# A change to a kernel

A Trainium2 kernel in raw Bass. Each change is traced through the code before it is run; then its result is given, and at the end why.

## The inputs

From the reference program:

~~~python
D_MODEL = 1024
BATCH = 1
SEQ = 1024
DEPTH = 1
DEC_BATCH = 8
DEC_SEQ = 4
PAST_LEN = 2048
PAGE_SIZE = 128
D_MIX = D_MODEL
D_SSM = D_MIX // 2
D_DIFF = D_MIX - D_SSM
P_SSM = 64
H_SSM = D_SSM // P_SSM
N_STATE = 128
SSM_GROUPS = 2
HEADS_PER_GROUP = H_SSM // SSM_GROUPS
CONV_W = 4
CONV_DIM = D_SSM + 2 * SSM_GROUPS * N_STATE
SSD_CHUNK = 128
DH_DIFF = 64
H_DIFF = D_DIFF // (2 * DH_DIFF)
Q_BLOCK = 128
N_BUCKETS = 32
REL_MAX_DIST = 128
N_KEYS = 128
N_EXPERTS = N_KEYS * N_KEYS
PEER_HEADS = 8
PEER_TOPK = 16
D_KEY = 256
PEER_BLOCK = 128
PLE_DIM = 256
IN_COLS = D_SSM + CONV_DIM + H_SSM + 3 * D_DIFF
SPLIT_AT = (D_SSM, D_SSM + CONV_DIM, D_SSM + CONV_DIM + H_SSM,
            D_SSM + CONV_DIM + H_SSM + D_DIFF, D_SSM + CONV_DIM + H_SSM + 2 * D_DIFF)
NEG_INF = -1e30
RMS_EPS = 1e-6
kernel_name = 'hybrid_ssd_diffattn_peer_step'
~~~

The reference program's inputs, by name, type and shape:

~~~text
x_prompt: float32 [1, 1024, 1024]
x_sample: float32 [8, 4, 1024]
cache_k: float32 [1, 160, 128, 4, 2, 64]
cache_v: float32 [1, 160, 128, 4, 128]
state_ssm: float32 [1, 8, 8, 64, 128]
state_conv: float32 [1, 8, 3, 1024]
page_table: int32 [8, 16]
p_prompt: float32 [1, 1, 1024, 256]
p_sample: float32 [1, 8, 4, 256]
g_mix: float32 [1, 1024]
w_in: float32 [1, 1024, 3080]
conv_w: float32 [1, 4, 1024]
conv_b: float32 [1, 1024]
dt_bias: float32 [1, 8]
a_log: float32 [1, 8]
d_skip: float32 [1, 8]
g_ssm_norm: float32 [1, 512]
lam_q1: float32 [1, 64]
lam_k1: float32 [1, 64]
lam_q2: float32 [1, 64]
lam_k2: float32 [1, 64]
g_diff_norm: float32 [1, 128]
rel_bias: float32 [32, 4]
w_out: float32 [1, 1024, 1024]
g_ffn: float32 [1, 1024]
w_query: float32 [1, 1024, 2048]
sub_keys: float32 [1, 2, 128, 128]
expert_u: float32 [1, 16384, 1024]
expert_v: float32 [1, 16384, 1024]
w_ple: float32 [1, 256, 1024]
w_ple_gate: float32 [1, 1024, 1024]
g_ple: float32 [1, 1024]
g_final: float32 [1024]
~~~

## The kernel

This version passes the check below. Parts that the changes do not touch are left out, as marked.

~~~python
import math
from contextlib import ExitStack
import concourse.bass as bass
from concourse import mybir
F32 = mybir.dt.float32
I32 = mybir.dt.int32
U32 = mybir.dt.uint32
ALU = mybir.AluOpType
ACT = mybir.ActivationFunctionType
AX_X = mybir.AxisListType.X
ds = bass.ds
P = 128
# ... lines 13 to 39 left out
PH, TOPK = 8, 16
# ... lines 41 to 89 left out
def project(nc, t, mid):
# ... lines 91 to 96 left out
    for c, (name, _) in enumerate(CHUNKS):
# ... lines 98 to 106 left out
        UNITS.append((c, name, "few", 0, 0))
# ... lines 108 to 129 left out
    with ExitStack() as ctx:
# ... lines 131 to 150 left out
        few = st.sb("few", [P, 2, P])
# ... lines 152 to 272 left out
        def unit(pe, n):
# ... lines 274 to 288 left out
            elif kind == "few":
# ... lines 290 to 314 left out
            else:
                taken(pe, unit_of("q", "few", 0))
# ... lines 317 to 463 left out
        def take_vector(dve, v, n):
# ... lines 465 to 468 left out
            if kind == "few":
# ... lines 470 to 474 left out
                elif name == "k":
                    v.did(dve.tensor_copy(few_qk[:, 1, :], bank[n % 2][:, 0:P]))
                    ins = dve.tensor_copy(few[:, slot, :], bank[n % 2][:, 0:P])
                else:
                    ins = dve.tensor_copy(few[:, slot, :], bank[n % 2][:, 0:P])
# ... lines 480 to 638 left out
        def few_tensor(pe, at):
# ... lines 640 to 683 left out
        def few_scalar(act, at):
            if at == 2:
                act.wait_ge(f_abs, 1)
                act.activation(f_ea[:], f_ea[:], ACT.Exp).then_inc(f_log, 1)
                act.wait_ge(f_log, 1)
                act.activation(f_ln[:], f_ea[:], ACT.Ln, bias=one[0:DEC]).then_inc(f_log, 1)
            elif at == 4:
                act.wait_ge(f_conv, 1)
                act.activation(f_xc, f_xw[:, 0, :], ACT.Silu).then_inc(f_act, 1)
                act.wait_ge(f_z_in, 32)
                act.activation(f_z, f_z, ACT.Silu).then_inc(f_gated, 1)
            elif at == 6:
                act.wait_ge(f_acs_up, 1)
                act.activation(f_dec[:], f_dec[:], ACT.Exp).then_inc(f_decays, 1)
                act.activation(f_eac[:], f_acs[:], ACT.Exp).then_inc(f_decays, 1)
                act.activation(f_et.rearrange("p b h -> p (b h)"), q_sm[:, 2 * HS:2 * HS + DEC_B * HS],
                               ACT.Exp).then_inc(f_decays, 1)
                act.wait_ge(f_less, 1)
                act.activation(f_el, f_el, ACT.Exp).then_inc(f_grown, 1)
            elif at == 7:
                act.wait_ge(f_turned, 1)
                act.activation(f_bcT, q_bc, ACT.Copy).then_inc(f_bc, 1)
            elif at == 10:
                act.wait_ge(f_y_up, 1)
                for i in range(G):
                    part = slice(i * HALF, (i + 1) * HALF)
                    act.activation(f_sq[:, part], f_y[:, part], ACT.Square, accum_out=f_ss[:, i:i + 1]).then_inc(f_squared, 1)
                act.wait_ge(f_squared, G)
                root(act, f_rs[:], f_ss[:], HALF, eps[0:DEC]).then_inc(f_rooted, 1)
# ... lines 713 to 716 left out
        def few_vector(dve, v, at):
# ... lines 718 to 796 left out
        with nc.Block() as block:
# ... lines 798 to 835 left out
            def _(pool):
                def rows_out(n):
# ... lines 838 to 842 left out
                    for q in range(4):
                        pool.dma_start(dst[at:at + DEC, c0 + q * P:c0 + (q + 1) * P],
                                       few[q * DEC:(q + 1) * DEC, slot, :]).then_inc(few_out[slot], 16)
# ... lines 846 to 853 left out
                for n in range(N):
# ... lines 855 to 857 left out
                    if kind == "few" and name != "q":
# ... lines 859 to 871 left out
                    if at is not None and at[1] == 3 and at[0]:
# ... lines 873 to 888 left out
            def _(act):
# ... lines 890 to 902 left out
                for n in range(N):
# ... lines 904 to 913 left out
                    if r is not None:
# ... lines 915 to 917 left out
                    elif UNITS[n][1:3] in (("x1", "few"), ("x0", "few")):
# ... lines 919 to 923 left out
                    if ssd_phase(n) is not None:
                        ssd_scalar(act, *ssd_phase(n))
                    if n >= FEW:
                        few_scalar(act, n - FEW)
                    if n == unit_of("k", "few", 0):
# ... lines 929 to 934 left out
            def _(dve):
# ... lines 936 to 949 left out
                for n in range(N):
# ... lines 951 to 955 left out
                    if n >= FEW + 8:
                        few_vector(dve, v, n - FEW)
                    take_vector(dve, v, n)
                    r = block_row(n)
                    if r is not None:
# ... lines 961 to 967 left out
                    if ssd_phase(n) is not None:
# ... lines 969 to 971 left out
                    if FEW <= n < FEW + 8:
                        few_vector(dve, v, n - FEW)
                few_vector(dve, v, N - FEW)
            @block.tensor
            def _(pe):
                pe.wait_ge(zeroed, 6)
                sum_tensor(pe, 0)
                for n in range(N):
# ... lines 980 to 990 left out
                    if ssd_phase(n) is not None:
# ... lines 992 to 996 left out
def lambdas(act, dve, v, lq, prod, sums, lam, ready, back):
    if dve is not None:
# ... lines 999 to 1447 left out
def experts(nc, t):
# ... lines 1449 to 1455 left out
    PAIRS = PH // 2
    TILES = NT
    LAST = NT - 1
    FULL = 4
# ... lines 1460 to 1462 left out
    FIRST_ROW = [GRP * min(k, FULL) for k in range(TILES)] + [GRP * FULL + 1]
    FIRST_U = [SLOTS * min(k, FULL) for k in range(TILES)] + [SLOTS * FULL + QUADS]
    BLOCKS = N_EXP // P
    BURST = 3
    ORDER = [2, 3, 1] + list(range(FULL, LAST))
    SMALL = VH - P * 2
    SMALL_RING = RING * 2 * D // SMALL
    def is_full(k):
        return k < FULL or k == LAST
    def tile_of(c):
        return next(k for k in range(TILES) if c < FIRST_CALL[k + 1])
    def place_of(c):
# ... lines 1475 to 1478 left out
        elif k < FULL or k == LAST:
            slot, size = (c - FIRST_CALL[1 if k < FULL else LAST]) % RING, 2 * D
        else:
            slot, size = (c - FIRST_CALL[FULL]) % SMALL_RING, SMALL
        return slot + (0 if is_full(k) else RING), slot * size, size
    def row_of(k, j):
        at = k - FULL
# ... lines 1486 to 1494 left out
    with ExitStack() as ctx:
# ... lines 1496 to 1548 left out
        (h_in, xT_a, xT_v, mT_a, mT_v, m_turned, h_parked, m_parked, mT_parked, m_in, aT_in, mT_in, h_dots, h_taken) = (
            st.sem(n) for n in ("h_in", "xT_a", "xT_v", "mT_a", "mT_v", "m_turned", "h_parked", "m_parked", "mT_parked",
                                "m_in", "aT_in", "mT_in", "h_dots", "h_taken"))
# ... lines 1552 to 1561 left out
        (turned, projected, h1_ready, squared, rooted, inverted, m_ready, scored, ranked,
         negated, grown, v_done, divided) = (
            st.sem(n) for n in (
                "turned", "projected", "h1_ready", "squared", "rooted", "inverted",
                "m_ready", "scored", "ranked", "negated", "grown", "v_done", "divided"))
        (few_in, few_turned, few_taken, few_projected, few_h1, few_squared, few_rooted, few_inverted, few_m, parked, few_scored,
         few_ranked, few_negated, few_grown, few_gates, few_idx, back_in) = (
            st.sem(n) for n in (
                "few_in", "few_turned", "few_taken", "few_projected", "few_h1", "few_squared", "few_rooted", "few_inverted",
                "few_m", "parked", "few_scored", "few_ranked", "few_negated", "few_grown", "few_gates",
# ... lines 1572 to 1605 left out
        def pause(steps):
            return (None for _ in range(steps))
        def quarter(j):
            return slice(j * SUB, (j + 1) * SUB)
        def groups_of(k):
            return GRP if k < FULL else 1 if k == LAST else 0
        def full_pair(q):
            return q if q < FIRST_PAIR[FULL] else q - FIRST_PAIR[LAST] + FIRST_PAIR[FULL]
        def after(*parts):
            for part in parts:
                yield from part
# ... lines 1617 to 1628 left out
        def h_row(c):
# ... lines 1630 to 1632 left out
            at = PLACES[c][1] + (0 if k - FULL < 2 else end - first - SUB)
# ... lines 1634 to 1649 left out
        def first_tensor(pe):
# ... lines 1651 to 1661 left out
            turn(pe, m).then_inc(m_turned, 1)
# ... lines 1663 to 1677 left out
        def first_scalar(act):
# ... lines 1679 to 1684 left out
            act.wait_ge(m_turned, 1)
            act.activation(aT[:, 0:4, :].rearrange("p k q -> p (k q)"), pt[0][:], ACT.Copy).then_inc(mT_a, 1)
            few_take(act, 1)
        def first_vector(dve):
# ... lines 1689 to 1696 left out
            dve.wait_ge(m_turned, 1)
# ... lines 1698 to 1712 left out
            dve.wait_ge(rooted, a + 1)
            dve.reciprocal(rs[:], rs[:]).then_inc(inverted, 1)
            dve.wait_ge(inverted, a + 1)
            dve.scalar_tensor_tensor(out=mix_of(a), in0=h1[:], scalar=rs[:], in1=g[:], op0=ALU.mult,
                                     op1=ALU.mult).then_inc(m_ready, 1)
        def ahead_sync(sp):
            def mix_load(a):
                k = ORDER[a - 1]
                if a == 1:
                    sp.wait_ge(copied, GRP)
                elif a > 2:
                    sp.wait_ge(m_turned, a - 1)
                    sp.wait_ge(m_parked, 16 * parked_m(a - 2))
                sp.dma_start(mix_of(a), t["mix"][k * P:(k + 1) * P, :]).then_inc(mix_in[(a + 1) % 2], 16)
            def h_load(a):
                k = ORDER[a - 1]
                if a == 1:
                    sp.wait_ge(seeded, 1)
                else:
                    sp.wait_ge(h_parked, 16 * (a - 1))
                    sp.wait_ge(m_ready, a)
                sp.dma_start(h1[:], t["x_all"][k * P:(k + 1) * P, :]).then_inc(h_in, 16)
            mix_load(1)
            mix_load(2)
            h_load(1)
# ... lines 1738 to 1743 stand in the diff
                if k < FULL:
                    sp.dma_start(t["park_m"][rows_k, :], mix_of(a)).then_inc(m_parked, 16)
                if a + 1 < LAST:
                    h_load(a + 1)
                sp.wait_ge(mT_a, a + 1)
                sp.wait_ge(mT_v, a + 1)
                if k >= FULL:
                    dst = t["park_mT"].rearrange("p (c q) -> p c q", q=4 * P)[:, :, (k - FULL) * P:(k - FULL + 1) * P]
                    sp.dma_start(dst, mT).then_inc(mT_parked, 16)
                elif k > 1:
                    sp.dma_start(t["park_aT"][(k - 2) * P:(k - 1) * P, :], mT.rearrange("p c q -> p (c q)")).then_inc(
                        mT_parked, 16)
                if a + 2 < LAST:
                    mix_load(a + 2)
        def parked_m(a):
            return sum(1 for k in ORDER[:a] if k < FULL)
        def parked_mT(a):
            return sum(1 for k in ORDER[:a] if k > 1)
        def ahead_tensor(pe):
            yield from pause(2)
            for a in range(1, LAST + 1):
                if a < LAST:
# ... lines 1766 to 1772 stand in the diff
                        pe.wait_ge(xT_v, a + 1)
                    else:
                        pe.wait_ge(h1_ready, 2 * a)
                    pe.wait_ge(m_ready, a)
                    turn(pe, mix_of(a - 1)).then_inc(m_turned, 1)
# ... lines 1778 to 1784 stand in the diff
                    pe.wait_ge(mT_a, a)
                    pe.wait_ge(mT_v, a)
                else:
                    pe.wait_ge(xT_a, a + 1)
                    pe.wait_ge(xT_v, a + 1)
                yield from out_project(pe, a, BURST)
                yield from pause(2)
# ... lines 1792 to 1802 stand in the diff
                    if ORDER[a - 2] == 1:
                        yield from pause(13)
                if a == LAST:
                    return
                yield from pause(8)
                square_scalar(act, a)
# ... lines 1809 to 1822 stand in the diff
                    if ORDER[a - 2] == 1:
                        yield from pause(13)
                if a == LAST:
                    return
                yield from pause(4)
                add_vector(dve, a, 0)
                yield from pause(3)
                add_vector(dve, a, 1)
                yield
        def take_turned(eng, a):
            eng.wait_ge(m_turned, a)
            if a > 2:
# ... lines 1835 to 1842 stand in the diff
                pe.wait_ge(aT_in, 16 * (k - 1))
            else:
                pe.wait_ge(mT_in, 16)
            pe.wait_ge(rows_a, FIRST_ROW[k])
            pe.wait_ge(rows_v, FIRST_ROW[k])
            done = 0
            for n in range(4):
                for c in range(KT):
                    if k == 1:
                        tokens_T = mT[:, c, :]
                    elif k < FULL:
                        tokens_T = aT[:, c, :]
                    else:
                        tokens_T = mT4[:, c, (k - FULL) * P:(k - FULL + 1) * P]
                    mm = pe.matmul(pk[n][:].rearrange("p j n -> p (j n)"), tokens_T, w2[:, c, n * 512:(n + 1) * 512],
                                   start=(c == 0), stop=(c == KT - 1))
                    if c == KT - 1:
                        mm.then_inc(scored, 1)
                    done += 1
                    if done % burst == 0:
                        yield from pause(every)
        def look_tensor(pe, k):
            if k == 1:
                yield from ahead_tensor(pe)
# ... lines 1867 to 1880 stand in the diff
                act.activation(gate_f[:, h, :], best[:, h, :], ACT.Exp, bias=neg[:, h:h + 1],
                               accum_out=total[:, h:h + 1]).then_inc(grown, 1)
                if h % 2:
                    yield
            yield from pause(4)
            act.wait_ge(divided, k)
            flat = gate_f[:].rearrange("p h k -> p (h k)")
            for j in range(GRP):
                for q in range(GRP):
                    act.activation(gate_cur[k % 2][quarter(q), j:SLOTS:GRP], flat[quarter(j), q:SLOTS:GRP], ACT.Copy).then_inc(gates_out, 1)
                    if q % 2:
                        yield
        def look_vector(dve, k, v):
            if k > 1:
                yield from pause(20)
            for n in range(PAIRS):
                dve.wait_ge(scored, 4 * k + n + 1)
                yield from search(dve, n, v, pk[n], ranked, PAIRS * k + n + 1, k - 1 if n == 0 else 0)
                if k > 1:
                    yield from pause(3)
            dve.tensor_scalar(neg[:], best[:, :, 0], -1.0, None, ALU.mult).then_inc(negated, 1)
            for j in range(GRP):
                for q in range(GRP):
                    dve.tensor_copy(idx_cur[k % 2][quarter(q), j:SLOTS:GRP],
                                    idx_f[quarter(j), q:SLOTS:GRP]).then_inc(idx_ready, 1)
                    if q % 2:
                        yield
            dve.wait_ge(grown, PH * k)
            v.step(dve.reciprocal(total[:], total[:]))
            dve.tensor_tensor(gate_f[:], gate_f[:], wide(total[:], [P, PH, TOPK]), ALU.mult).then_inc(divided, 1)
        def dense_tensor(pe):
# ... lines 1912 to 1928 left out
        def dense_scalar(act):
            step, lag = 0, 2
            for b in range(BLOCKS):
                at = (KT * (b + 1) - 1) // BURST + lag
                yield from pause(at - step)
                step = at
                act.wait_ge(h_dots, b + 1)
                if b >= 2:
                    act.wait_ge(h_out[b % 2], 16 * (b // 2))
                act.activation(h_buf[b % 2], pt[b % 2][:], ACT.Gelu).then_inc(h_taken, 1)
        def block_load(sp, b):
            if b >= 3:
                sp.wait_ge(h_dots, b - 2)
            sp.dma_start(block_buf[b % 3], t["uT"][b * P:(b + 1) * P, :].rearrange("p (c e) -> p c e", e=P)).then_inc(
                block_in[b % 3], 16)
        def block_store(sp, b):
            sp.wait_ge(h_taken, b + 1)
            dst = bass.AP(t["expert_vh"].tensor, b * P * VH, [[VH, P], [V_AT + D, 2], [1, V_AT]])
            sp.dma_start(dst, h_buf[b % 2].rearrange("p (a q) -> p a q", q=V_AT)).then_inc(h_out[b % 2], 16)
        def stored_out(sp, k):
            sp.wait_ge(out_v, k)
            sp.wait_ge(out_a, k)
            sp.dma_start(t["h2"][(k - 1) * P:k * P, :], work[:]).then_inc(stored, 16)
        def tokens_load(sp, k):
            sp.wait_ge(mT_parked, 16 * (LAST - 2))
            sp.wait_ge(projected, 2 * LAST)
            if k > 2:
# ... lines 1956 to 1966 stand in the diff
            sp.wait_ge(m_ready, LAST)
            if k > 1:
                sp.wait_ge(seeded, k)
            sp.dma_start(h1[:], t["park_h"][(k - 1) * P:k * P, :]).then_inc(h_in, 16)
        def search(dve, n, v, s, ranked, rank, freed):
            for j in range(4):
                v.did(dve.max(top[:, j, 0:8], s[:, j, :]))
            yield
            v.settle()
            for j in range(4):
                v.did(dve.match_replace(s_less[:, j, :], top[:, j, 0:8], s[:, j, :], NEG))
            yield
            v.settle()
            for j in range(4):
                v.did(dve.max(top[:, j, 8:16], s_less[:, j, :]))
            yield
            for j in range(4):
                v.did(dve.max_index(top_i[:, j, 0:8], top[:, j, 0:8], s[:, j, :]))
            yield
            v.settle()
            for j in range(4):
                v.did(dve.max_index(top_i[:, j, 8:16], top[:, j, 8:16], s_less[:, j, :]))
            yield
            for h in range(2):
                v.did(dve.tensor_tensor(cand[:, h], wide(top[:, 2 * h, :], [P, TOPK, TOPK]),
# ... lines 1992 to 2005 left out
            dve.max(best[:, 2 * n + 1, 8:16], cand_less[:, 1, :]).then_inc(ranked, 1)
            yield
            v.settle()
            dve.wait_ge(ranked, rank)
# ... lines 2010 to 2043 left out
                mm = pe.transpose(few_bank[:, c, :], m_few[:, c * P:(c + 1) * P], ident[0:DEC, 0:DEC])
            mm.then_inc(few_turned, 1)
        def few_take(act, k):
            act.wait_ge(few_turned, k + 1)
            act.activation(few_T[:], few_bank, ACT.Copy).then_inc(few_taken, 1)
        def few_project(pe):
            pe.wait_ge(few_taken, 1)
            for c in range(KT):
                for q in range(GRP):
                    mm = pe.matmul(acc[0][quarter(q), 0:D // GRP], few_T[:, c, :], wo[:, c, q * (D // GRP):(q + 1) * (D // GRP)],
                                   start=(c == 0), stop=(c == KT - 1), tile_position=(0, q * SUB))
            mm.then_inc(few_projected, 1)
        def few_add(dve):
            dve.wait_ge(few_projected, 1)
            for q in range(GRP):
                part = h1_few[:, q * (D // GRP):(q + 1) * (D // GRP)]
                dve.tensor_tensor(part, part, acc[0][quarter(q), 0:D // GRP], ALU.add).then_inc(few_h1, 1)
        def few_square(act):
            act.wait_ge(few_h1, GRP)
            act.activation(sq_few, h1_few, ACT.Square, accum_out=few_ssq).then_inc(few_squared, 1)
            act.wait_ge(few_squared, 1)
            root(act, few_rs, few_ssq, D, eps[0:DEC]).then_inc(few_rooted, 1)
        def few_norm(dve):
            dve.wait_ge(few_rooted, 1)
            dve.reciprocal(few_rs, few_rs).then_inc(few_inverted, 1)
            dve.wait_ge(few_inverted, 1)
# ... lines 2070 to 2076 stand in the diff
                                   w2[:, c, q * 512:(q + 1) * 512], start=(c == 0), stop=(c == KT - 1),
                                   tile_position=(0, q * SUB))
                if c == KT - 1:
# ... lines 2080 to 2100 stand in the diff
            for h in range(2):
                act.activation(flat[:, h, :], best[:, h, :], ACT.Exp, bias=neg[:, h:h + 1],
                               accum_out=total[:, h:h + 1]).then_inc(few_grown, 1)
        def first_found(dve, v, n):
            v.settle()
            dve.tensor_scalar(neg[:, 2 * n:2 * n + 2], best[:, 2 * n:2 * n + 2, 0], -1.0, None, ALU.mult).then_inc(negated0, 1)
            at, end = n * QUADS, (n + 1) * QUADS
            for j in range(GRP):
                for q in range(GRP):
                    dve.tensor_copy(idx_cur[0][quarter(q), at + j:end:GRP], idx_f[quarter(j), at + q:end:GRP]).then_inc(
                        idx0, 1)
                if j % 2:
                    yield
        def first_divide(dve, v, n):
            two = slice(2 * n, 2 * n + 2)
            dve.wait_ge(grown0, 2 * (n + 1))
            v.step(dve.reciprocal(total[:, two], total[:, two]))
            dve.tensor_tensor(gate_f[:, two], gate_f[:, two], wide(total[:, two], [P, 2, TOPK]), ALU.mult).then_inc(
                divided0, 1)
        def first_grow(act, n):
            act.wait_ge(ranked, n + 1)
            act.wait_ge(negated0, n + 1)
            for h in range(2 * n, 2 * n + 2):
                act.activation(gate_f[:, h, :], best[:, h, :], ACT.Exp, bias=neg[:, h:h + 1],
                               accum_out=total[:, h:h + 1]).then_inc(grown0, 1)
        def first_gates(act, n):
            act.wait_ge(divided0, n + 1)
            flat = gate_f[:].rearrange("p h k -> p (h k)")
            at, end = n * QUADS, (n + 1) * QUADS
            for j in range(GRP):
                for q in range(GRP):
                    act.activation(gate_cur[0][quarter(q), at + j:end:GRP], flat[quarter(j), at + q:end:GRP],
                                   ACT.Copy).then_inc(gates0, 1)
                yield
        def rest_vector(dve, v):
            for n in range(1, PAIRS):
                dve.wait_ge(scored, n + 1)
                for step, _ in enumerate(search(dve, n, v, pk[n], ranked, n + 1, 0)):
                    if n >= 2 and step == 6:
                        first_divide(dve, v, n - 1)
# ... lines 2141 to 2147 stand in the diff
                first_grow(act, n)
# ... lines 2149 to 2155 stand in the diff
        def fold_out(eng, c):
            if c in (1, 3):
                eng.wait_ge(fold_taken[1], c // 2 + 1)
            else:
                eng.wait_ge(fold_taken[0], c // 2 + 1 if c < 4 else c - 1)
        def fold_queries(pe, first, last):
            for c in range(first, last):
                if c % 4 == 0:
                    pe.wait_ge(wq_in[c // 4], 16)
                if c == 0:
                    pe.wait_ge(keys_in, 32)
                elif c == 1:
                    pe.wait_ge(few_h1, GRP)
                else:
                    fold_out(pe, c - 2)
                if c == 5:
                    pe.wait_ge(few_taken, 2)
                for j in range(KT):
                    mm = pe.matmul(fold_bank(c)[j // 4][:, j % 4 * P:(j % 4 + 1) * P] if c % 2 else fold_bank(c)[j // 4][:, j % 4, :],
                                   wqT[:, c, j * P:(j + 1) * P], keysT[:, c % 2, :], start=True, stop=True)
                mm.then_inc(folded, 1)
        def fold_take(eng, copy, half, cs):
            for c in cs:
                eng.wait_ge(folded, c + 1)
                cols = slice(c * KEYS, (c + 1) * KEYS)
# ... lines 2181 to 2292 left out
        def end_tensor(pe, j):
# ... lines 2294 to 2307 left out
            yield from pause(5)
# ... lines 2309 to 2334 left out
            yield from pause(SLOT - 16)
        def end_scalar(act, begun, closed):
            if begun is not None:
# ... lines 2338 to 2345 left out
            if closed is not None:
# ... lines 2347 to 2355 left out
            yield from pause(4)
            if begun is not None:
# ... lines 2358 to 2362 left out
            yield from pause(4)
            if closed is not None:
# ... lines 2365 to 2367 left out
                act.wait_ge(e_squared, j + 2 if begun is not None else j + 1)
# ... lines 2369 to 2373 left out
            yield from pause(SLOT - 8)
        def end_vector(dve, begun, closed):
            yield from pause(6)
            if closed is not None:
# ... lines 2378 to 2388 left out
            yield from pause(1 if closed is not None else 3)
            if begun is not None:
# ... lines 2391 to 2396 left out
            yield from pause(5)
            if closed is not None:
# ... lines 2399 to 2409 left out
            yield from pause(SLOT - 14)
# ... lines 2411 to 2472 left out
            dve.wait_ge(e_rooted2, LAST + 1)
            dve.reciprocal(rs2[j], rs2[j]).then_inc(e_inverted2, 1)
            dve.wait_ge(e_inverted2, LAST + 1)
            dve.wait_ge(few_g2_in, 16 * GRP)
            dve.scalar_tensor_tensor(out=few_y, in0=h3_few, scalar=rs2[j], in1=few_g2, op0=ALU.mult, op1=ALU.mult).then_inc(
                y_up, 1)
        def ends(part, eng, k):
            yield from pause(4)
            if k == LAST - 1:
                for j in range(LAST - 1):
                    yield from part(eng, j, j - 1 if j else None)
            else:
                yield from part(eng, LAST - 1, LAST - 2)
                yield from part(eng, None, LAST - 1)
        def ends_tensor(pe, k):
            yield from pause(4)
            for j in range(LAST - 1) if k == LAST - 1 else (LAST - 1,):
                yield from end_tensor(pe, j)
        def scale_gate(act):
            act.wait_ge(gate_in, 32)
            act.wait_ge(g1_in, 16)
            act.activation(same_token.rearrange("p (q t) -> p q t", q=GRP), pick_row[:].unsqueeze(1).to_broadcast([P, GRP, SUB]),
                           ACT.Copy).then_inc(same_up, 1)
            for c in range(KT):
                act.activation(wg[:, c, :], wg[:, c, :], ACT.Copy, scale=g1[:, c:c + 1]).then_inc(scaled_in, 1)
# ... lines 2498 to 2504 stand in the diff
            def _(sp):
                sp.dma_start(m[:], t["mix"][0:P, :]).then_inc(mix_in[1], 16)
                sp.dma_start(h1[:], t["x_all"][0:P, :]).then_inc(h_in, 16)
                sp.dma_start(m_few, t["mix"][SEQ:SEQ + DEC, :]).then_inc(few_in, 16)
                sp.dma_start(h1_few, t["x_all"][SEQ:SEQ + DEC, :]).then_inc(few_in, 16)
                sp.dma_start(g[:], spread(t["g_ffn"])).then_inc(g_in, 16)
                for c in range(2):
                    sp.dma_start(keysT[:, c, :], t["keysT"][:, c, :]).then_inc(keys_in, 16)
                sp.wait_ge(wo_in, 16 * KT)
                for n in range(4):
                    src = t["w_queryT"][4 * n * P:4 * (n + 1) * P, :].rearrange("(c p) d -> p c d", p=P)
                    sp.dma_start(wqT[:, 4 * n:4 * n + 4, :], src).then_inc(wq_in[n], 16)
                sp.dma_start(pick_row[:], t["pick_row"]).then_inc(consts, 16)
                sp.wait_ge(few_h1, GRP)
                sp.dma_start(t["park"][0:DEC, :], h1_few).then_inc(parked, 16)
                sp.wait_ge(few_m, 1)
                sp.dma_start(t["park"][DEC:2 * DEC, :], m_few).then_inc(parked, 16)
                ahead_sync(sp)
                rows_load(sp, 1)
                tokens_load(sp, 2)
                sp.wait_ge(mT_parked, 16 * (LAST - 2))
                sp.wait_ge(projected, 2 * LAST)
                sp.dma_start(mT4.rearrange("p c q -> p (c q)"), t["park_mT"]).then_inc(mT_in, 16)
                for b in range(3):
                    block_load(sp, b)
                starts = {(k - 1) * SLOTS * BURST // KT: k for k in range(1, FULL)}
# ... lines 2531 to 2539 left out
                for k in range(FULL, LAST):
# ... lines 2541 to 2561 left out
            def _(pool):
                pool.iota(iota_i, pattern=[[1, TOPK]], base=0, channel_multiplier=0).then_inc(iota_up, 1)
                fold_out(pool, 2 * PH - 1)
                for k in range(TILES):
# ... lines 2566 to 2569 left out
                    for i in range(TILE_CALLS[k]):
# ... lines 2571 to 2573 left out
                        if c == FIRST_CALL[1] + RING - 1:
                            pool.wait_ge(m_parked, 16 * (FULL - 1))
                            pool.wait_ge(mT_parked, 16 * (LAST - 2))
                            pool.wait_ge(m_turned, LAST)
                        if c == FIRST_CALL[FULL]:
                            for n in range(2):
                                pool.wait_ge(h_out[n], 16 * BLOCKS // 2)
                        if freed_by(c) is not None:
                            pool.wait_ge(v_used, freed_by(c) // PAIR + 1)
                        slot, at, _ = PLACES[c]
                        index = bass.IndirectOffsetOnAxis((idx_cur[k % 2] if k < LAST else idx_few)[:, i:i + 1], 0)
                        if is_full(k):
                            pool.indirect_dma_start(ring_flat[:, at:at + 2 * D], None, t["expert_uv"], index).then_inc(
                                came[slot], 16)
                        else:
                            first, end = row_of(k, i % GRP)
                            pool.indirect_dma_start(ring_flat[:, at:at + end - first], None, t["expert_vh"], index,
                                                    element_offset=first).then_inc(came[slot], 16)
            @block.scalar
            def _(act):
                act.dma_start(ident[:], t["ident"]).then_inc(ident_in, 16)
                for k in range(KT):
                    act.dma_start(wo[:, k, :], t["w_out"][k * P:(k + 1) * P, :]).then_inc(wo_in, 16)
                act.wait_ge(set_up, 2)
                first_scalar(act)
                fold_take(act, lambda out, src: act.activation(out, src, ACT.Copy), 0, range(4, 2 * PH))
                first_grow(act, 0)
                for j in range(GRP):
                    rows_scalar(act, 0, j)
                for _ in first_gates(act, 0):
                    pass
                act.wait_ge(consts, 16)
                dense = dense_scalar(act)
                for k in range(TILES):
                    if k == 0:
                        sides = [ahead_scalar(act), after(rest_scalar(act), look_scalar(act, 1))]
# ... lines 2610 to 2616 stand in the diff
                    else:
                        act.wait_ge(few_gates, 1)
                    for q in range(FIRST_PAIR[k], end):
                        i = (q - FIRST_PAIR[k]) * PAIR
                        if is_full(k):
                            f = full_pair(q)
                            half = f % HALVES
                            if k == 0 and i % QUADS == 0:
                                act.wait_ge(gates0, GRP * GRP * (i // QUADS + 1))
                            act.wait_ge(u_used, PAIR * (f + 1))
                            act.activation(act_out[:, half, :], dots[:, half, :], ACT.Gelu).then_inc(gelu_done, 1)
                            act.wait_ge(gelu_done, f + 1)
                            for p in range(PAIR):
                                act.activation(coef[:, half, p:p + 1], act_out[:, half, p:p + 1], ACT.Copy,
                                               scale=(gate_cur[k % 2] if k < LAST else gate_few)[:, i + p:i + p + 1]).then_inc(coef_ready, 1)
                            if q >= HALVES:
                                act.wait_ge(v_used, q + 1 - HALVES)
                            act.wait_ge(coef_ready, PAIR * (f + 1))
                            for p in range(PAIR):
                                ins = act.activation(diag[:, q % HALVES, p, :], pick_row[:], ACT.Copy, scale=coef[:, half, p:p + 1])
                            ins.then_inc(diag_ready, 1)
                        for _ in range(PAIR):
                            for side in sides:
                                next(side, None)
                        if k and q == FIRST_PAIR[k]:
                            out_scalar(act, k - 1)
                        if k + 1 < TILES and q + 2 >= end:
                            if k + 1 < LAST:
                                for side in sides:
                                    if side is not dense or k == FULL - 1:
# ... lines 2647 to 2651 left out
                    for side in sides:
                        if side is not dense:
                            for _ in side:
                                pass
                out_scalar(act, LAST)
                last_scalar(act)
            @block.vector
            def _(dve):
                v = Tally(dve, v_done)
                dve.memset(eps[:], EPS).then_inc(set_up, 1)
                dve.wait_ge(iota_up, 1)
                dve.tensor_copy(iota[:], iota_i).then_inc(set_up, 1)
                dve.wait_ge(g_in, 16)
                dve.wait_ge(set_up, 2)
                first_vector(dve)
                dve.wait_ge(scored, 1)
                for _ in search(dve, 0, v, pk[0], ranked, 1, 0):
                    pass
                for _ in first_found(dve, v, 0):
                    pass
                rest = rest_vector(dve, v)
                first_divide(dve, v, 0)
                for j in range(GRP):
                    rows_vector(dve, 0, j)
                for k in range(TILES):
# ... lines 2677 to 2683 stand in the diff
                    if FULL <= k < LAST:
                        dve.wait_ge(gates_out, GRP * GRP * k)
                    for i in range(n):
                        c = FIRST_CALL[k] + i
                        q = c // PAIR
                        if is_full(k):
                            f = full_pair(q)
                            j = i % groups_of(k)
                            if i < groups_of(k):
                                dve.wait_ge(rows_a, FIRST_ROW[k] + j + 1)
                                dve.wait_ge(rows_v, FIRST_ROW[k] + j + 1)
                            landed(dve, c)
                            if f >= HALVES and c % PAIR == 0:
                                dve.wait_ge(gelu_done, f + 1 - HALVES)
                            u = keys_row(c)
                            dve.tensor_tensor_reduce(out=u, in0=u, in1=rows[:, j, :], scale=1.0, scalar=0.0, op0=ALU.mult,
                                                     op1=ALU.add,
                                                     accum_out=dots[:, f % HALVES, c % PAIR:c % PAIR + 1]).then_inc(u_used, 1)
                        else:
                            landed(dve, c)
                            if c % PAIR == 0:
                                dve.wait_ge(v_used, q + 1 - HALVES)
                            ins = dve.scalar_tensor_tensor(out=diag[:, q % HALVES, c % PAIR, :], in0=h_row(c),
                                                           scalar=gate_cur[k % 2][:, i:i + 1], in1=pick_row[:],
                                                           op0=ALU.mult, op1=ALU.mult)
                            if c % PAIR:
                                ins.then_inc(diag_v, 1)
                        if i + GRP == n and k + 1 < LAST:
                            for side in sides:
# ... lines 2713 to 2718 left out
                        for side in sides:
# ... lines 2720 to 2722 left out
                    for side in sides:
# ... lines 2724 to 2728 left out
            def _(pe):
                pe.wait_ge(ident_in, 16)
                first_tensor(pe)
                dense = dense_tensor(pe)
                for k in range(TILES):
                    sides = beside(k, lambda n: look_tensor(pe, n), few_tensor(pe), lambda n: ends_tensor(pe, n), dense)
# ... lines 2735 to 2755 left out
                    for q in range(FIRST_PAIR[k], FIRST_PAIR[k + 1]):
                        if is_full(k):
                            pe.wait_ge(diag_ready, full_pair(q) + 1)
                        else:
                            pe.wait_ge(diag_v, q - FIRST_PAIR[FULL] + 1)
# ... lines 2761 to 2775 left out
                        for _ in range(PAIR):
                            for side in sides:
                                next(side, None)
                        if last == 2 and k + 1 < LAST:
                            for side in sides:
                                if side is not dense or k == FULL - 1:
                                    for _ in side:
                                        pass
                            if k + 1 < FULL:
# ... lines 2785 to 2787 left out
                    for side in sides:
                        if side is not dense:
# ... lines 2790 to 2793 left out
_SCRATCH = {
# ... lines 2795 to 2797 left out
    "park_h": ((PT - 1) * P, D), "park_m": (3 * P, D), "park_aT": (2 * P, D), "park_mT": (P, KT * 4 * P),
# ... lines 2799 to 2883 left out
~~~

## The check

Each version is built for the chip and then run in the instruction-level simulator with its race detector on. The run must end, and the outputs must be finite and agree with the reference within bounds. A version can fail by a data race, a semaphore race, a deadlock, NaN or inf, wrong values, a read of memory that it has not written, or a refusal by the build. The simulator fills memory that was never written with NaN and refuses most reads of bytes that still belong to an earlier tile.

## Change 1, to the kernel above

~~~diff
--- before.py
+++ after.py
@@ -1738,6 +1738,10 @@
             for a in range(1, LAST):
                 k = ORDER[a - 1]
                 rows_k = slice((k - 1) * P, k * P)
+                if a == LAST - 1:
+                    sp.wait_ge(m_turned, LAST - 1)
+                    sp.wait_ge(m_parked, 16 * (FULL - 1))
+                    sp.dma_start(m[:], t["park_m"][0:P, :]).then_inc(m_in, 16)
                 sp.wait_ge(h1_ready, 2 * (a + 1))
                 sp.dma_start(t["park_h"][rows_k, :], h1[:]).then_inc(h_parked, 16)
                 sp.wait_ge(m_ready, a + 1)
@@ -1766,7 +1770,7 @@
                     pe.wait_ge(mix_in[(a + 1) % 2], 16 * (a // 2 + 1))
                     pe.wait_ge(h1_ready, 2 * a)
                     turn(pe, mix_of(a)).then_inc(turned, 1)
-                yield from pause(3)
+                yield from pause(2)
                 if a > 1:
                     if a < LAST:
                         pe.wait_ge(xT_a, a + 1)
@@ -1778,7 +1782,7 @@
                     if ORDER[a - 2] == 1:
                         yield from pause(2)
                         yield from score_tensor(pe, 1, BURST, 1)
-                yield from pause(3)
+                yield from pause(2)
                 if a == LAST:
                     return
                 if a > 1:
@@ -1792,11 +1796,11 @@
         def ahead_scalar(act):
             yield from pause(4)
             for a in range(1, LAST + 1):
-                yield from pause(3)
+                yield from pause(2)
                 if a < LAST:
                     act.wait_ge(turned, a + 1)
                     act.activation(aT[:, 0:4, :].rearrange("p k q -> p (k q)"), pt[0][:], ACT.Copy).then_inc(xT_a, 1)
-                yield from pause(3)
+                yield from pause(2)
                 if a > 1:
                     take_turned(act, a)
                     act.activation(mT[:, 0:4, :].rearrange("p k q -> p (k q)"), pt[0][:], ACT.Copy).then_inc(mT_a, 1)
@@ -1809,14 +1813,14 @@
         def ahead_vector(dve):
             yield from pause(4)
             for a in range(1, LAST + 1):
-                yield from pause(2)
+                yield
                 if a > 1:
                     norm_vector(dve, a - 1)
                 yield
                 if a < LAST:
                     dve.wait_ge(turned, a + 1)
                     dve.tensor_copy(aT[:, 4:8, :].rearrange("p k q -> p (k q)"), pt[1][:]).then_inc(xT_v, 1)
-                yield from pause(3)
+                yield from pause(2)
                 if a > 1:
                     take_turned(dve, a)
                     dve.tensor_copy(mT[:, 4:8, :].rearrange("p k q -> p (k q)"), pt[1][:]).then_inc(mT_v, 1)
@@ -1835,8 +1839,9 @@
                 eng.wait_ge(mT_parked, 16 * parked_mT(a - 2))
         def score_tensor(pe, k, burst, every):
             pe.wait_ge(ranked, PAIRS * k)
+            if k == FULL + 2:
+                pe.wait_ge(few_ranked, 1)
             if k == 1:
-                pe.wait_ge(few_ranked, 1)
                 pe.wait_ge(mT_a, 1 + ORDER.index(1) + 1)
                 pe.wait_ge(mT_v, 1 + ORDER.index(1) + 1)
             elif k < FULL:
@@ -1867,14 +1872,14 @@
             else:
                 yield from pause(2)
                 yield from score_tensor(pe, k, 1, 2)
-            yield from pause(4 if k == 1 else 50)
+            yield from pause(4 if k == 1 else 50 if k < FULL else 26)
             if k < FULL:
                 pe.wait_ge(ranked, PAIRS * (k + 1))
                 pe.wait_ge(m_in, 16 * k)
                 copy_rows(pe, k, (0, 1))
             yield
         def look_scalar(act, k):
-            yield from pause(58 if k == 1 else 84)
+            yield from pause(49 if k == 1 else 84)
             act.wait_ge(ranked, PAIRS * (k + 1))
             act.wait_ge(negated, k)
             for h in range(PH):
@@ -1956,11 +1961,8 @@
                 sp.wait_ge(scored, 4 * k)
             sp.dma_start(aT[:].rearrange("p c q -> p (c q)"), t["park_aT"][(k - 2) * P:(k - 1) * P, :]).then_inc(aT_in, 16)
         def rows_load(sp, k):
-            if k == 1:
-                sp.wait_ge(m_turned, LAST)
-            elif k < FULL:
+            if 1 < k < FULL:
                 sp.wait_ge(copied, FIRST_ROW[k])
-            if k < FULL:
                 sp.wait_ge(m_parked, 16 * (FULL - 1))
                 sp.dma_start(m[:], t["park_m"][(k - 1) * P:k * P, :]).then_inc(m_in, 16)
             sp.wait_ge(h_parked, 16 * (LAST - 1))
@@ -2070,7 +2072,7 @@
             dve.scalar_tensor_tensor(out=m_few, in0=h1_few, scalar=few_rs, in1=g[0:DEC], op0=ALU.mult,
                                      op1=ALU.mult).then_inc(few_m, 1)
         def few_tensor(pe):
-            pe.wait_ge(ranked, 1)
+            pe.wait_ge(ranked, PAIRS * (FULL + 2))
             for c in range(KT):
                 for q in range(GRP):
                     mm = pe.matmul(pk[0][quarter(q)].rearrange("p j n -> p (j n)"), few_T[:, c, :],
@@ -2080,21 +2082,21 @@
                     mm.then_inc(few_scored, 1)
                 yield
         def few_vector(dve, v):
+            yield from pause(6)
             dve.wait_ge(few_scored, 1)
             for step, _ in enumerate(search(dve, 0, v, pk[0], few_ranked, 1, 0)):
-                if step == 6:
-                    first_divide(dve, v, PAIRS - 1)
                 if step not in (3, 8):
                     yield
             v.settle()
             dve.tensor_copy(idx_few[:], idx_f[:, 0:QUADS]).then_inc(few_idx, 1)
             dve.tensor_scalar(neg[:, 0:2], best[:, 0:2, 0], -1.0, None, ALU.mult).then_inc(few_negated, 1)
-            yield from pause(5)
+            yield from pause(3)
             dve.wait_ge(few_grown, 2)
             v.step(dve.reciprocal(total[:, 0:2], total[:, 0:2]))
             flat = gate_few[:].rearrange("p (h k) -> p h k", h=2)
             dve.tensor_tensor(flat, flat, wide(total[:, 0:2], [P, 2, TOPK]), ALU.mult).then_inc(few_gates, 1)
         def few_scalar(act):
+            yield
             act.wait_ge(few_ranked, 1)
             act.wait_ge(few_negated, 1)
             flat = gate_few[:].rearrange("p (h k) -> p h k", h=2)
@@ -2141,7 +2143,9 @@
                     if step not in (3, 8):
                         yield
                 yield from first_found(dve, v, n)
-            yield from few_vector(dve, v)
+            yield from pause(4)
+            first_divide(dve, v, PAIRS - 1)
+            yield from pause(4)
         def rest_scalar(act):
             yield from pause(12)
             for n in range(1, PAIRS):
@@ -2149,7 +2153,6 @@
                 yield from pause(6)
                 yield from first_gates(act, n)
                 yield from pause(3)
-            few_scalar(act)
         wqT = ring[:].rearrange("p r d -> p (r d)").rearrange("p (c d) -> p c d", d=D)
         def fold_bank(c):
             return (pk[2], pk[3]) if c % 2 == 0 else acc
@@ -2498,7 +2501,9 @@
                 yield
         def beside(k, look, few, end, dense):
             if k == 0:
-                return [look(1), few] if few is not None else [look(1)]
+                return [look(1)]
+            if k == FULL:
+                return [after(look(k + 1), few)]
             return [look(k + 1) if k + 1 < LAST else end(k)] + ([dense] if k < FULL else [])
         with nc.Block() as block:
             @block.sync
@@ -2610,7 +2615,7 @@
                     elif k == LAST - 1:
                         sides = [scale_gate(act), ends(end_scalar, act, k)]
                     else:
-                        sides = beside(k, lambda n: look_scalar(act, n), None, lambda n: ends(end_scalar, act, n), dense)
+                        sides = beside(k, lambda n: look_scalar(act, n), few_scalar(act), lambda n: ends(end_scalar, act, n), dense)
                     end = FIRST_PAIR[k + 1]
                     if k < LAST:
                         act.wait_ge(gates_out, GRP * GRP * k)
@@ -2677,7 +2682,7 @@
                     if k == 0:
                         sides = [ahead_vector(dve), after(rest, look_vector(dve, 1, v))]
                     else:
-                        sides = beside(k, lambda n: look_vector(dve, n, v), None, lambda n: ends(end_vector, dve, n), iter(()))
+                        sides = beside(k, lambda n: look_vector(dve, n, v), few_vector(dve, v), lambda n: ends(end_vector, dve, n), iter(()))
                     n = TILE_CALLS[k]
                     if k == FULL:
                         dve.wait_ge(consts, 16)
~~~

### Trace

1. The hunks in order.
 - `ahead_sync`: at `a == LAST - 1`, a load of `park_m[0:P]` into `m`, with increment of `m_in`.
 - `ahead_tensor`, `ahead_scalar`, `ahead_vector`: two pauses shortened in each.
 - `score_tensor`: the `few_ranked` wait moves from k=1 to k=6.
 - `look_tensor`: final pause 26 for k≥FULL. `look_scalar`: 58 to 49 for k=1.
 - `rows_load`: k=1 loses its `m` load and the `m_turned` wait.
 - `few_tensor`: waits `ranked` ≥ 24. `few_vector`: pause 6 in front, no `first_divide`, inner pause 3. `few_scalar`: one yield in front.
 - `rest_vector`: pause 4, `first_divide(3)`, pause 4. `rest_scalar`: no `few_scalar`.
 - `beside` and both call sites: few work moves to k=FULL, behind `look(5)`.

2. Constants. `park_mT` holds four tiles, so k runs 4..7, LAST=8, `ORDER=[2,3,1,4,5,6,7]`. PAIRS=4, KT=8. The startup increment of `mix_in[1]` puts a=0 in `m`; even a appears to use `m`, odd a the other buffer (`mix_of` is not printed).

3. Does the early load of `m` overwrite live bytes? The last even tile is a=6. PE turns it in iteration 7, bringing `m_turned` to 7, after `pe.wait_ge(m_ready, a)`. The new line waits `m_turned` ≥ LAST-1 = 7. No later mix load targets that parity, since `a + 2 < LAST` stops at mix 7. The norm for a=7 writes the odd buffer. Tile 0's copy from `m` is behind `copied` ≥ GRP in `mix_load(1)`.

4. Is `park_m[0:P]` written by then? Three parks give 48, and the line waits `16 * (FULL - 1)` = 48. Can SP block for ever there? Iteration a=6 already ended on `mT_a` and `mT_v` ≥ 7, which follow `m_turned` 7. Both waits can be met. The `m_in` count is still 16 for tile 1, then 32 and 48 from `rows_load(2)` and `rows_load(3)`.

5. What did the removed `m_turned` ≥ 8 protect? The next loads are h1, aT and mT4. SP iteration 7 waits `mT_a`, `mT_v` ≥ 8, both after turn 8; `m_ready` ≥ LAST remains for h1; aT and mT4 retain `mT_parked` ≥ 96 and `projected` ≥ 16. The order survives by other waits.

6. Tile 0 pauses. For full tiles, step s of ACT or PE needs DVE calls through the end of its pair. The old DVE and ACT iteration is 14 yields, the new one 12; PE also loses 2. At a=2: PE turns at about 14; ACT and DVE copy at 18; PE turns the mix at 16 and blocks on ACT step 18, one pair ahead, as before. ACT squares at 16 and the DVE norm comes at 17, after call 17, which closes ACT's pair. DVE add 0 keeps its distance from `out_project`. At a=4 the 13-step pauses remain, giving square 65, norm 66. The final trip a=8 returns after its take.

7. Does `look_vector(1)` now begin too early? Let S be the yields of `search` (partly left out). DVE reaches `scored` ≥ 5 at 3S+8, formerly 3S+(S-2)+5 = 4S+3. PE scores tile 1 only after `mT_a`, `mT_v` ≥ 4, taken at step 4+36+4 = 44, formerly 52. ACT step 44 needs call 45, formerly 53. Since the old version ran, 4S+3 ≥ 53, so S ≥ 13; then 3S+8 ≥ 47, which is past 45. No cycle here.

8. ACT in tile 0. `rest_scalar` takes 12+39 = 51, plus 49 gives 100; DVE's `negated` comes at 7S+8, 106 for S=14 and 99 for S=13. Formerly 109 against 115 or 107. DVE moves by S-5 and ACT by 9, so the distance holds exactly when S=14. `grown` is complete at ACT 103, before DVE asks.

9. `first_divide(3)` is at 3S+4 and waits `grown0` 8, issued around ACT step 38. `first_gates(3)` asks at 44, at or near that point. `look_vector(1)` rewrites `best`, `neg` only after this wait on the same queue, so ACT's reads are complete.

10. Few work at k=4, data. PE waits `ranked` ≥ 24: tiles 0..5 give 4 each, all through `look_vector(5)`, so `pk[0]` is fully read. `score_tensor(6)` waits `few_ranked` before rewriting it. DVE's few search rewrites `best` after `grown` ≥ 40. ACT writes `total[:,0:2]` after having waited `divided` ≥ 5. Tile 6's search comes after `few_grown` ≥ 2 on DVE. `few_scored` is incremented once, outside the q loop. w2 is still needed by tiles 6 and 7. `few_T` must live until here; it is written as a tensor of its own, but its allocation is left out.

11. Few work, order. PE: 2+64+26+1 = 93, last matmul at step 100, in the pair that needs DVE call 101 through `diag_v`. DVE asks `few_scored` at 20+4(S+3)+8+6 = 4S+46: 98 for S=13, which would lock, and 102 for S=14, which clears. S is not printed. Step 8's shift of 9 points to 14; the 16-step spacing of `score_tensor` would fit 13. This remains the open danger.

12. ACT has no pair wait at k=4, so `few_scalar` may block harmlessly. With S=14 DVE negates at 114 and waits `few_grown` at 117, before its flush near 124 if a tile has 128 calls. `gate_few` and `idx_few` are needed only at k=LAST, behind `few_gates`; Pool's own wait is among lines left out.

13. Weighing. No data or PSUM conflict is found; the new load of `m` is closed by `sp.wait_ge(m_turned, LAST - 1)`. The riskiest new access is PE's few matmul into `pk[0]`, closed by `pe.wait_ge(ranked, PAIRS * (FULL + 2))` and `few_ranked` before tile 6. The one fault that could still appear is a deadlock at `few_scored` should `search` yield 13 times. The retuned pauses agree best with 14, so the forecast is a pass with that reservation.

Verdict before the run: it passes the check (chance of passing: 70 in 100).

### Result

The version deadlocked.

~~~text
DeadlockException: Deadlock detected!
simulate(): machine quiescent with 49 timeline(s) still parked — deadlock:
  core 0 I-11751: parked on SemWait { wait: SyncWait { sync_type: semaphore, id: 126, ant_name: Some("ex_v_used"), wait_mode: sem_ge_imm, wait_value: Some(306), wait_reg: None }, receive_overhead_ns: 8 }
  core 0 I-16593: parked on SemWait { wait: SyncWait { sync_type: semaphore, id: 179, ant_name: Some("ex_few_ranked"), wait_mode: sem_ge_imm, wait_value: Some(1), wait_reg: None }, receive_overhead_ns: 4 }
  core 0 I-20385: parked on SemWait { wait: SyncWait { sync_type: semaphore, id: 178, ant_name: Some("ex_few_scored"), wait_mode: sem_ge_imm, wait_value: Some(1), wait_reg: None }, receive_overhead_ns: 7 }
[cut]
~~~

## Trying a fix

Step 11 found this lock. The wait on `few_scored` is DVE's; `few_ranked` is then ACT's, and `v_used` 306 is likely Pool's. With 64 pairs a tile, it means tile 4's pair 49 (calls 98, 99) never ran on PE, which fits S=13 and a park after call 98. Final pause 26 in `look_tensor` is four too long.

~~~diff
--- before.py
+++ after.py
@@ -1873,5 +1873,5 @@
                 yield from pause(2)
                 yield from score_tensor(pe, k, 1, 2)
-            yield from pause(4 if k == 1 else 50 if k < FULL else 26)
+            yield from pause(4 if k == 1 else 50 if k < FULL else 22)
             if k < FULL:
                 pe.wait_ge(ranked, PAIRS * (k + 1))
~~~

PE now starts the few matmuls at step 89 and ends them at 96, in the pair that needs call 97, while DVE asks after call 98. The `ranked` 24 wait still guards `pk[0]`, and DVE reaches it by step 81, before PE asks. Later tiles have nothing behind this pause. The main risk is a later fault never reached before, such as the lifetime of `few_T` or the left-out allocations, since the run stopped in tile 4. Chance of passing: 85 in 100.

The patched version passed the check.

The run confirms that tile 4 and all later tiles finish; it was not run on a chip. The patch cures the cycle by moving PE's few matmuls four steps earlier, and keeps the whole change. "Four too long" is false: pause 23 would end them at step 97, which needs only call 97. S=13 rests on left-out lines of `search`. A longer `pause(6)` in `few_vector` is another place to mend.

## Why change 1 failed

DVE's queue is in order, so its wait on `few_scored` may stand only after every `diag_v` increment that PE needs to reach the eighth few matmul. Step 11's yield counts show this. Before the change the few work ran beside tile 0, with PE's part a side of its own that waited only for `ranked` 1, and DVE's part behind `rest_vector`.

A chip would hang as well, on the code's own evidence: an in-order queue waits for work that depends on that queue's later instructions.

The trace in hindsight. Step 11 reached the exact place and wrote "98 for S=13, which would lock", then left S open. Step 8 had picked 14 on the assumption that ACT's and DVE's shifts must be equal. Nothing demands that: by step 8's own figures, S=13 gives 100 against 99, so the awaited `negated` still comes first.

The printed spacing pointed to 13. `score_tensor(pe, k, 1, 2)` finishes a bank every 8·2 = 16 steps, and `look_vector` takes S+3 per bank. `look_scalar` pauses 84, while `negated` follows 20+4(S+3) yields, which is 84 for S=13. Step 11 named the first match, and step 13 overruled it.

With S=13 the patched version puts the eighth few matmul at step 96, in the pair that ends with call 97, so it comes before DVE's wait.

To carry over. When side work is moved between tiles in a kernel paced by yields, count for each queue the call in which the wait and its producer run, and require that the waiting queue has already issued everything the producer's queue needs. Pin an unknown yield count from the tuned pauses of the passing code, and do not assume that two shifts must match.
